# Hybrid attention and pooling mixer followed by a top-four mixture of experts

A Trainium2 kernel in Tile, and a series of changes to it. Each change is traced through the code, then its result is given.

The kernel mixes 256 tokens through attention and pooling branches, normalizes them into `x1`, and routes each token to four of 32 experts. For each expert, matmuls against one-hot slot matrices gather up to 64 tokens into one of the three `xg` buffers. `gemm1` puts gate features in rows 0 to 63 of `hs` and up features in rows 64 to 127; `act_steps` transposes `hs`, adds the bias held in `b1T` and forms `a`; `gemm2` multiplies `a` by `moe_w2`, and `scatter` adds the gated result into PSUM accumulators. Weights stream through rings of 128 by 2048 buffers, `overflow` handles experts with more than 64 tokens under a runtime condition, and the last expert is computed in column pieces that lead into the final normalization. Dependencies tracked on the buffers order the engines, and the pinned engine wrappers keep chosen instructions in program order.

## The inputs

The reference program's inputs, by name, type and shape:

~~~text
x: float32 [1, 256, 1024]
w_in: float32 [1, 1024, 6432]
b_in: float32 [1, 6432]
pool_w: float32 [1, 4, 128, 128]
pool_b: float32 [1, 4, 128]
pool_scale: float32 [1, 512]
cmp_pos: float32 [1, 2, 32, 64]
cmp_w1: float32 [1, 2, 2048, 256]
cmp_b1: float32 [1, 2, 256]
cmp_w2: float32 [1, 2, 256, 64]
cmp_b2: float32 [1, 2, 64]
w_up: float32 [1, 3, 512, 1024]
w_o: float32 [1, 1024, 1024]
ln1_g: float32 [1, 1024]
ln1_b: float32 [1, 1024]
router_w: float32 [1, 1024, 32]
router_b: float32 [1, 32]
moe_w1: float32 [1, 32, 1024, 2048]
moe_b1: float32 [1, 32, 2048]
moe_w2: float32 [1, 32, 1024, 1024]
moe_b2: float32 [1, 32, 1024]
ln2_g: float32 [1, 1024]
ln2_b: float32 [1, 1024]
~~~

## The kernel

This version passes the check below. Parts that the changes do not touch are left out, as marked.

~~~python
from contextlib import ExitStack
import numpy as np
import concourse.bass as bass
import concourse.tile as tile
from concourse import mybir
from concourse.bass import ds
from concourse._compat import with_exitstack
F32 = mybir.dt.float32
F32R = mybir.dt.float32r
BF = mybir.dt.bfloat16
I32 = mybir.dt.int32
U32 = mybir.dt.uint32
AF = mybir.ActivationFunctionType
OP = mybir.AluOpType
AX = mybir.AxisListType
PSUM = bass.MemoryType.PSUM
D = 1024
T = 256
E = 32
FF = 1024
K = 4
SLOTS = 64
ALPHA = 2.0 ** 0.25
EPS = 1e-5
NEG = -1e30
NA = 8
NB = 8
NC = 5
WARM_X = 24, 3, 3, 3, 14
WARM_R = 3, 10, 8
SUMS = 8
MID = 13
LIMIT = 7.0
C_GM = 3360
class Pinned:
    def __init__(self, tc, engine):
        self.tc, self.engine = tc, engine
    def __getattr__(self, name):
        f = getattr(self.engine, name)
        return lambda *a, **k: self.tc.keep_in_program_order(f(*a, **k))
@with_exitstack
def hybrid(ctx: ExitStack, tc: tile.TileContext, A, out, dbg=None):
    nc = tc.nc
    PE, DVE, ACT = Pinned(tc, nc.tensor), Pinned(tc, nc.vector), Pinned(tc, nc.scalar)
    GPS = Pinned(tc, nc.gpsimd)
    A = {n: a[0] for n, a in A.items()}
    def dump(name, src):
        if dbg and name in dbg:
            nc.gpsimd.dma_start(dbg[name], src)
    ring_a = ctx.enter_context(tc.tile_pool(name="ring_a", bufs=NA, side="left"))
    consts = ctx.enter_context(tc.tile_pool(name="consts", bufs=1, side="left"))
# ... lines 52 to 54 left out
    def new_w():
        r = order[turn[0] % len(order)]
        turn[0] += 1
        return rings[r].tile([128, 2048], F32, name="w")
    def load_w(src, k, c):
        v = new_w()[:, :k * c].rearrange("p (k c) -> p k c", k=k)
        i = nc.sync.dma_start(v, src)
        if 'c' in rings:
            tc.keep_in_program_order(i)
        return v
    def split(hi, lo, src, copy=nc.vector.tensor_copy, sub=nc.vector):
        copy(hi, src)
        return sub.tensor_tensor(lo, src, hi.bitcast(F32), op=OP.subtract).ins
    def mm3(p, a, b, first, last, pe=nc.tensor, **kw):
        ah, al = a
        bh, bl = b
        pe.matmul(p, ah, bh, start=first, stop=False, **kw)
        pe.matmul(p, ah, bl, start=False, stop=False, **kw)
        pe.matmul(p, al, bh, start=False, stop=last, **kw)
    ident = consts.tile([128, 128], F32, name="ident")
    ident_b = consts.tile([128, 128], BF, name="ident_b")
    iota_e = consts.tile([128, E], F32, name="iota_e")
    nc.gpsimd.iota(iota_e, pattern=[[1, E]], base=0, channel_multiplier=0,
                   allow_small_or_imprecise_dtypes=True)
    iota_s = consts.tile([128, SLOTS], F32, name="iota_s")
    nc.gpsimd.iota(iota_s, pattern=[[1, SLOTS]], base=1, channel_multiplier=0,
                   allow_small_or_imprecise_dtypes=True)
    before = consts.tile([128, 128], BF, name="before")
    ones_b = consts.tile([128, 128], BF, name="ones_b")
    nc.vector.memset(ones_b, 1.0)
    eps_c = consts.tile([128, 1], F32, name="eps_c")
    nc.vector.memset(eps_c, EPS)
    rws = consts.tile([128, 2, 8, E], F32, name="rws")
    rw, rwg = rws[:, 0], rws[:, 1]
    rb = consts.tile([1, E], F32, name="rb")
    cnts = consts.tile([1, E + 1], I32, name="cnts")
    rbg = cnts[:, :E].bitcast(F32)
    b1T = consts.tile([128, 16, E], F32, name="b1T")
    x1 = consts.tile([128, 2, D], F32, name="x1")
    def statistics(st):
        mv = lp.tile([128, 2], F32, name="bn_mv", bufs=2)
        DVE.bn_aggr(mv, st)
        rs = lp.tile([128, 1], F32, name="rstd", bufs=2)
        ACT.activation(rs, mv[:, 1:2], AF.Sqrt, bias=eps_c, scale=1.0)
        return mv[:, 0:1], rs
    mx = ExitStack()
    lp = ctx.enter_context(tc.tile_pool(name="late", bufs=1, side="right"))
    xp = ctx.enter_context(tc.tile_pool(name="ring_x", bufs=2, side="right", reuse_waits="tile"))
    lw = ExitStack()
    wp = lw.enter_context(tc.tile_pool(name="latew", bufs=1, side="right", reuse_waits="tile"))
    ps = mx.enter_context(tc.tile_pool(name="mixps", bufs=2, space=PSUM))
    ex = ExitStack()
    mp = ex.enter_context(tc.tile_pool(name="early", bufs=1, side="left"))
    mf = ex.enter_context(tc.tile_pool(name="earlyf", bufs=1, side="left"))
    wk = ex.enter_context(tc.tile_pool(name="earlywk", bufs=2, side="left"))
    jp = wk.tile([128, 128], F32, name="jp", tag="pu")
# ... lines 111 to 115 left out
    def mm_tile(cols=256):
        return ps.tile([128, 512], F32, name="mm", bufs=3)[:, :cols]
# ... lines 118 to 123 left out
    def win(*cols):
        w = new_w().rearrange("p (k c) -> p k c", k=8)
        o = 0
        for c0, c1 in cols:
            nc.sync.dma_start(w[:, :, o:o + c1 - c0], wr[:, :, c0:c1])
            o += c1 - c0
        return w
    rows = mp.tile([128, 128], F32, name="rows")
    nc.vector.memset(rows, 0.0)
    nrow = [0]
    def put_rows(src, n):
        r = nrow[0]
        nc.sync.dma_start(rows[r:r + n, :src.shape[-1]], src)
        nrow[0] += n
        return r
    def seg(a, b):
        return A['b_in'][a:b].rearrange("(r c) -> r c", c=128)
    def win_tile():
        return new_w().rearrange("p (k c) -> p k c", k=8)
    def win_part(w, o, c0):
        nc.sync.dma_start(w[:, :, o:o + 128], wr[:, :, c0:c0 + 128])
    w_cmp, w_kd, w_vd = win_tile(), win_tile(), win_tile()
    wgf = mp.tile([128, 8, 32], F32, name="wgf", tag="s1")
    R_A = put_rows(seg(0, 1792), 14)
    win_part(w_cmp, 0, 1024)
    R_POS = put_rows(A['cmp_pos'].rearrange("v (j l) d -> (v j) (l d)", l=2), 32)
    win_part(w_cmp, 128, 1152)
    nrow[0] = 64
    R_F = put_rows(seg(1816, 2840), 8)
    win_part(w_kd, 0, 1280)
    R_G = put_rows(seg(C_GM, C_GM + 3072), 24)
    win_part(w_kd, 128, 1536)
    R_GF = put_rows(A['b_in'][3352:3360].unsqueeze(0), 1)
# ... lines 157 to 160 left out
    R_PB = put_rows(A['pool_b'], 4)
    R_PS = put_rows(A['pool_scale'].rearrange("(r c) -> r c", c=128), 4)
# ... lines 163 to 165 left out
    R_L = put_rows(A['ln1_g'].rearrange("(r c) -> r c", c=128), 8)
    put_rows(A['ln1_b'].rearrange("(r c) -> r c", c=128), 8)
    bv = mf.tile([128, 768], F32, name="bv")
# ... lines 169 to 172 left out
    jp2 = wk.tile([128, T], F32, name="jp2", tag="u")
    nc.gpsimd.iota(jp2, pattern=[[1, T]], base=0, channel_multiplier=-1,
                   allow_small_or_imprecise_dtypes=True)
    negb = mf.tile([128, 128], BF, name="negb")
    nc.vector.tensor_scalar(negb, jp, 0.0, NEG, op0=OP.is_gt, op1=OP.mult)
    tri = mp.tile([128, T], F32, name="tri")
    nc.vector.tensor_scalar(tri, jp2, 0.0, -1.0, op0=OP.is_ge, op1=OP.mult)
    cval = wk.tile([128, 256], F32, name="cval", tag="u")
    nc.gpsimd.iota(cval, pattern=[[-128, 2], [0, 8], [16, 16]], base=31, channel_multiplier=-1,
                   allow_small_or_imprecise_dtypes=True)
    cneg = mp.tile([128, 256], BF, name="cneg")
    nc.vector.tensor_scalar(cneg, cval, 0.0, NEG, op0=OP.is_gt, op1=OP.mult)
    cok = mp.tile([128, 256], F32, name="cok")
    nc.vector.tensor_scalar(cok, cval, 0.0, None, op0=OP.is_le)
    bval = mp.tile([128, 8], F32, name="bval")
    nc.gpsimd.iota(bval, pattern=[[-16, 8]], base=0, channel_multiplier=1,
                   allow_small_or_imprecise_dtypes=True)
    blk = mp.tile([128, 8], F32, name="blk")
    nc.vector.tensor_scalar(blk, bval, 0.0, None, op0=OP.is_ge)
    blk2 = mp.tile([128, 8], F32, name="blk2")
    nc.vector.tensor_scalar(blk2, bval, 16.0, None, op0=OP.is_lt)
    nc.vector.tensor_tensor(blk, blk, blk2, op=OP.mult)
    cnt = mp.tile([128, 16], F32, name="cnt")
    nc.gpsimd.iota(cnt, pattern=[[1, 16]], base=1, channel_multiplier=0,
                   allow_small_or_imprecise_dtypes=True)
    rcnt = mp.tile([128, 16], F32, name="rcnt")
    nc.vector.reciprocal(rcnt, cnt)
    warm_p = ps.tile([128, 512], F32, name="sc", bufs=2)[:, :128]
    def warm0(n):
        for i in range(n):
            PE.matmul(warm_p, ones_b, ones_b, start=(i == 0), stop=(i == n - 1))
    def split_pair(w, k):
        return [w[:, v].rearrange("p (k c) -> p k c", k=k) for v in range(2)]
    def hi_lo(k):
        return split_pair(wp.tile([128, 2, 1024], F32R, name="ws", bufs=3), k)
    xh = xp.tile([128, 8, T], F32R, name="xh", tag="w")
    xl = xp.tile([128, 8, T], F32R, name="xl", tag="w")
# ... lines 210 to 222 left out
    bc = lp.tile([128, 128], F32, name="bc")
    bch = lp.tile([128, 24], F32, name="bch")
    def turn_rows(h, pe, dve):
        r = slice(h * 64, (h + 1) * 64)
        p = mm_tile(64)
        pe.transpose(p, rows[r], ident[r, r])
        dve.tensor_copy(bc[:, r], p)
    def col(r):
        return bc[:, r:r + 1]
    def fm(w, c0, parts=None, pe=None, p=None):
        hi, lo = parts or hi_lo(8)
        if not parts:
# ... lines 235 to 244 left out
        return p
    def tokmajor(w, c0, n, dst, bias, pe=nc.tensor):
        q = 1024 // n
        parts = []
# ... lines 249 to 258 left out
    hps = ps.tile([128, 256], F32, name="hps", tag="pv", bufs=1)
# ... lines 260 to 263 left out
    cmp_p = [fm(None, 0, w0, PE, ps.tile([128, 512], F32, name="ptp", bufs=2)[:, :256])]
    kd_parts = [None, None]
    def kd_split(br):
        kd_parts[br] = hi_lo(8)
        split(*kd_parts[br], w_kd[:, :, br * 128:(br + 1) * 128], ACT.copy, DVE)
    kd_split(0)
    turn_rows(0, PE, DVE)
    cmp_p.append(fm(None, 0, w1, PE, ps.tile([128, 512], F32, name="ptp", bufs=2)[:, :256]))
    kd_split(1)
    for i in range(2):
        p = cmp_p[i]
        kw = mp.tile([128, 16, 2, 16], F32, name=f"kwin{i}", tag="kv2", bufs=2)
        nc.gpsimd.memset(kw, 0.0)
        for g in range(2):
            k2 = wk.tile([128, T], F32, name="k2", tag="u")
# ... lines 279 to 290 left out
    nc3 = mf.tile([72, T], BF, name="nc3")
    nc.gpsimd.memset(nc3, 0.0)
    kd = []
    for br in range(2):
        p = fm(None, 0, kd_parts[br])
        kt = mp.tile([128, 2, T], F32, name=f"kd{br}")
# ... lines 297 to 304 left out
    gt = mp.tile([128, 2, 24], F32, name="gt")
    lf = mp.tile([128, 2, 8], F32, name="lf")
    wgh = mp.tile([128, 8, 32], F32R, name="wgh")
    wgl = mp.tile([128, 8, 32], F32R, name="wgl")
# ... lines 309 to 312 left out
    zT = mp.tile([32, T], F32, name="zT")
    nc.scalar.activation(zT, p, AF.Identity, bias=bc[:32, R_GF:R_GF + 1], scale=1.0)
    vd = mp.tile([128, 2, 2, 128], F32, name="vd")
# ... lines 316 to 320 left out
    z = mp.tile([128, 2, 32], F32, name="z")
# ... lines 322 to 325 left out
    a = mp.tile([128, 2, 8], F32, name="fabs")
# ... lines 327 to 332 left out
    def cmp_load(j2):
        return [load_w(A['cmp_w1'][i].rearrange("(j p) h -> p j h", p=128)[:, j2 * 8:(j2 + 1) * 8, :], 8, 256)
                for i in range(2)]
    def cmp_mm(ws, j2):
        for j in range(8):
            for i in range(2):
                jj = j2 * 8 + j
                o = jj % 2 * 64 + i * 32
                nc.tensor.matmul(hps[o:o + 32, :], kwin[i][:, jj], ws[i][:, j, :], start=(jj < 2), stop=(jj > 13))
    qn = mp.tile([128, 4, T], F32, name="qn")
# ... lines 343 to 350 left out
    nr = wk.tile([40, T], F32, name="nr", tag="u")
# ... lines 352 to 356 left out
    def y_tiles(n):
        ys[n] = split_pair(wp.tile([128, 2, 1024], F32R, name="ys", bufs=2), 4)
        return ys[n]
    nc.sync.dma_start(bv[:, 256:768], A['b_in'][2840:3352].partition_broadcast(128))
    cb1 = mp.tile([64, 256], F32, name="cb1")
    for i in range(2):
        nc.sync.dma_start(cb1[i * 32:(i + 1) * 32, :], A['cmp_b1'][i].partition_broadcast(32))
    cw2 = mp.tile([128, 2, 2, 64], F32, name="cw2")
    for i in range(2):
        nc.sync.dma_start(cw2[:, i], A['cmp_w2'][i].rearrange("(k p) d -> p k d", p=128))
    cb2 = mp.tile([128, 64], F32, name="cb2")
# ... lines 368 to 371 left out
    pw = mp.tile([128, 4, 128], F32, name="pw")
    nc.sync.dma_start(pw, A['pool_w'].rearrange("g c d -> c g d"))
    y_tiles(0)
    gate = [wp.tile([128, T], F32, name=f"gate{j}") for j in range(8)]
    mg = [wp.tile([128, T], F32, name=f"mg{j}") for j in range(8)]
    qf = mf.tile([128, 4, T], F32, name="qf")
    kf = mf.tile([128, 4, T], F32, name="kf")
    vf = mf.tile([128, 2, 512], F32, name="vf")
# ... lines 380 to 394 left out
    def pool_units():
        yh, yl = ys[0]
        sums = []
        for gi in range(4):
# ... lines 399 to 401 left out
            u = wk.tile([128, T], F32, name="pu", bufs=2)
            nc.scalar.activation(u, p, AF.Identity, bias=col(R_A + gi), scale=1.0)
            s = u
            for lv in range(gi + 1):
                sh = 1 << lv
                s2 = wk.tile([128, T], F32, name="us", bufs=4)
# ... lines 408 to 420 left out
    def pool_out(gi, s, yh, yl):
        p = mm_tile(256)
        nc.tensor.matmul(p, pw[:, gi, :], s, start=True, stop=True)
        yf = wk.tile([128, T], F32, name="yf", tag="u")
        nc.vector.tensor_scalar(yf, p, col(R_PB + gi), col(R_PS + gi), op0=OP.add, op1=OP.mult)
        split(yh[:, gi], yl[:, gi], yf)
    def gate_units(n):
        for c in range(4):
            w = win((C_GM + n * 1024 + c * 256, C_GM + n * 1024 + (c + 1) * 256))
            for i in range(2):
                p = fm(w, i * 128)
                j = c * 2 + i
                nc.scalar.activation(gate[j], p, AF.Tanh, bias=bch[:, n * 8 + j:n * 8 + j + 1], scale=0.5)
                if pending:
                    pending.pop()()
                yield
    def load_up(n, h):
        return load_w(A['w_up'][n].rearrange("(k p) d -> p k d", p=128)[:, :, h * 512:(h + 1) * 512], 4, 512)
# ... lines 439 to 460 left out
    def stream_b():
        yield from fox_units()
        yield from pool_units()
        yield from gate_units(0)
        yield from up_units(0)
        done.append(0)
        yield from gate_units(1)
    def cmp_steps():
        hb = wk.tile([64, 256], F32, name="hb", tag="u")
        hu = wk.tile([64, 256], F32, name="hu", tag="pu")
# ... lines 471 to 473 left out
        h3 = wk.tile([64, 256], F32, name="h3", tag="u")
# ... lines 475 to 480 left out
        w2k = mp.tile([128, 2, 2, 64], F32, name="w2k", tag="s1")
# ... lines 482 to 487 left out
        hT = mp.tile([128, 2, 64], F32, name="hT")
# ... lines 489 to 491 left out
        hv = mp.tile([128, 2, 2, 4, 16], F32, name="hv")
# ... lines 493 to 501 left out
        kcb = mp.tile([128, 2, 2, 16], F32, name="kcb")
# ... lines 503 to 507 left out
        vcs = mp.tile([128, 64], F32, name="vcs")
# ... lines 509 to 514 left out
        sp = ps.tile([128, 512], F32, name="sc", bufs=2)[:, :256]
# ... lines 516 to 521 left out
        cm = mp.tile([128, 16], F32, name="cm")
        nc.vector.tensor_reduce(cm, sp3, axis=AX.X, op=OP.max)
        cp = mp.tile([128, 16, 16], F32, name="cp")
        nc.vector.tensor_tensor(cp, sp3, cm.unsqueeze(2).to_broadcast([128, 16, 16]), op=OP.subtract)
        nc.scalar.activation(cp, cp, AF.Exp, scale=0.125)
        cs = mp.tile([128, 16], F32, name="cs")
# ... lines 528 to 539 left out
    vcb = mp.tile([128, 8, 64], F32, name="vcb", tag="kv2", bufs=2)
    ptc = mp.tile([128, T], F32, name="ptc")
    gt4 = gt.rearrange("p t (h b) -> p t h b", b=3)
    COLS = (slice(0, 128), slice(128, 384))
    def score(q, kk, gates, fox):
        S = [ps.tile([128, 512], F32, name="sc", bufs=2) for _ in range(2)]
        P = [wk.tile([128, 384], F32, name="P", bufs=4) for _ in range(2)]
# ... lines 547 to 559 left out
        nm = wk.tile([128, 2, 2], F32, name="nmx", bufs=4)
        sm = wk.tile([128, 2, 2], F32, name="smx", bufs=4)
# ... lines 562 to 579 left out
    def turn_p(P):
        PT = []
        for hp in range(2):
            tp = ps.tile([128, 512], F32, name="ptp", bufs=2)[:, :384]
            for b in range(3):
                nc.tensor.transpose(tp[:, b * 128:(b + 1) * 128], P[hp][:, b * 128:(b + 1) * 128], ident)
            pt = wk.tile([128, 384], F32, name="PT", bufs=2)
            nc.scalar.copy(pt, tp)
            PT.append(pt)
        return PT
    def pv(yps, PT, vv, first):
        for t in range(2):
            for hp in range(2):
                nc.tensor.matmul(yps[hp * 64:(hp + 1) * 64, t * 128:], vv(t, hp), PT[hp][:, 256 * t:256 + 128 * t],
                                 start=(first and t == 0), stop=False, skip_group_check=True)
    def stream_a():
# ... lines 596 to 604 left out
        def sc(job):
            n, i, br = job
            if n == 1:
                return score(qn[:, i], kd[br][:, i // 2], gt4[:, :, 2 * i:2 * i + 2, br + 1], None)
            return score(qf[:, i], kf[:, i], None, 2 * i)
        P = sc(jobs[0])
        yield
        yield
        for m, (n, i, br) in enumerate(jobs):
            Pn = sc(jobs[m + 1]) if m + 1 < len(jobs) else None
            yield
            PT = turn_p(P)
            yield
            if br == 0:
                yps = ps.tile([128, T], F32, name="yps", tag="pv", bufs=1)
# ... lines 620 to 633 left out
            P = Pn
    sel8 = mf.tile([72, 8], BF, name="sel8")
# ... lines 636 to 639 left out
    def units(n):
        for _ in range(n):
            next(b)
# ... lines 643 to 650 left out
    for v in 'bd':
        rings[v] = ctx.enter_context(tc.tile_pool(name=f"ring_{v}", bufs=NB // 2, side="left", reuse_waits="tile"))
# ... lines 653 to 668 left out
    for dt in up_units(2, wu):
        mgh.append(wp.tile([128, T], F32R, name="mgh", tag=f"gate{dt}"))
        mgl.append(wp.tile([128, T], F32R, name="mgl", tag=f"mg{dt - 1}") if dt else
                   lp.tile([128, 1024], F32R, name="mgl", tag="ext")[:, :T])
# ... lines 673 to 675 left out
    def wo_split(k, copy, sub):
        wos[k] = [v.rearrange("p k c -> p (k c)") for v in (y_tiles(3) if k in (0, 1, 4, 5) else hi_lo(1))]
        split(*wos[k], wo[k // 2][:, k % 2], copy, sub)
    def wo_mm(p, t, k, h, first, last, pe=nc.tensor, part=slice(0, 512)):
        s = slice(t * 128, (t + 1) * 128)
        hs = slice(h * 512 + part.start, h * 512 + part.stop)
        mm3(p[h][:, part], (mgh[k][:, s], mgl[k][:, s]), [v[:, hs] for v in wos[k]], first, last, pe, skip_group_check=True)
    stats1 = [lp.tile([128, 4, 6], F32, name=f"stats{t}") for t in range(2)]
    def residual(p, t, h, part=slice(0, 512)):
        c = x1[:, t, h * 512 + part.start:h * 512 + part.stop]
        DVE.scalar_tensor_tensor(c, c, ALPHA, p[h][:, part], op0=OP.mult, op1=OP.add)
    def bn1(t, h, q):
        c = h * 2 + q
        DVE.bn_stats(stats1[t][:, c, :], x1[:, t, c * 256:(c + 1) * 256])
    def center(t, h, s):
        v = x1[:, t, h * 512:(h + 1) * 512]
        DVE.tensor_scalar(v, v, s[0], s[1], op0=OP.subtract, op1=OP.mult)
    def gain(t, h, v, eng=DVE):
        c = slice(h * 512, (h + 1) * 512)
        x = x1[:, t, c]
        eng.tensor_tensor(x, x, gb[:, v, c], op=(OP.mult, OP.add)[v])
    def norm1(t, h, s):
        c = slice(h * 512, (h + 1) * 512)
        v = x1[:, t, c]
        DVE.scalar_tensor_tensor(v, v, s[0], gb[:, 0, c], op0=OP.subtract, op1=OP.mult)
        DVE.scalar_tensor_tensor(v, v, s[1], gb[:, 1, c], op0=OP.mult, op1=OP.add)
    p0 = [mm_tile(512) for _ in range(2)]
    p1 = [ps.tile([128, 512], F32, name="sc", bufs=2) for _ in range(2)]
# ... lines 704 to 710 left out
    ext = lp.tile([128, 1024], F32, name="ext")
    G = lp.tile([128, 2, E], F32, name="G")
    M = lp.tile([128, 2, E], BF, name="M")
    rk = lp.tile([128, 2, E], F32, name="rk")
    tops, hots = [], []
    def turn_x1(t, p, kq):
        for j in range(4):
            k = kq * 4 + j
            PE.transpose(p[:, j * 128:(j + 1) * 128], x1[:, t, k * 128:(k + 1) * 128], ident)
    def logits(p, xT, kq, w, b):
        for k in range(kq * 4, kq * 4 + 4):
            PE.matmul(p, xT[:, k], w[:, k, :], start=(k == 0), stop=False)
        if kq:
            PE.matmul(p, ident[0:1, 0:1].to_broadcast([1, 128]), b, start=False, stop=True)
    def choose(p, t):
        top = lp.tile([128, 8], F32, name="top", bufs=2)
        DVE.max(top, p)
        ix = lp.tile([128, 8], U32, name="ix", bufs=2)
        DVE.max_index(ix, top, p)
        tops.append(top)
        return ix
    def chosen(ix, t):
        oh = lp.tile([128, K, E], F32, name="oh", bufs=2)
        DVE.tensor_tensor(oh, iota_e[:, None, :].to_broadcast([128, K, E]),
                          ix[:, :K].unsqueeze(2).to_broadcast([128, K, E]), op=OP.is_equal)
        with nc.allow_low_precision("zeros and ones"):
            DVE.tensor_reduce(M[:, t, :], oh.rearrange("p k e -> p e k"), axis=AX.X, op=OP.add)
        hots.append(oh)
    def rank(p, t):
        PE.matmul(p, before, M[:, t], start=True, stop=(t == 0))
        if t:
            PE.matmul(p, ones_b, M[:, 0], start=False, stop=True)
        return p
    def ranked(p, t):
        DVE.scalar_tensor_tensor(rk[:, t], p, 1.0, M[:, t], op0=OP.add, op1=OP.mult)
    S = ext[:, 768:1024].rearrange("p (t x s) -> p t x s", t=2, x=2)
    def slots(src, ts, dve=nc.vector):
        n = src.shape[-1]
        sh = [128, ts.stop - ts.start, n, SLOTS]
        return dve.tensor_tensor(S[:, ts, :n], src.unsqueeze(3).to_broadcast(sh),
                                 iota_s[:, None, None, :].to_broadcast(sh), op=OP.is_equal).ins
    def gather(p, t, ks, n, pe=nc.tensor):
        c = n * SLOTS
        for j, k in enumerate(ks):
            i = pe.matmul(p[:, j * c:(j + 1) * c], x1[:, t, k * 128:(k + 1) * 128],
                          S[:, t, :n].rearrange("p x s -> p (x s)"),
                          start=(t == 0 and j == 0), stop=(t == 1 and k == ks[-1]), skip_group_check=True)
        return i.ins
    ACT.activation(lp.tile([128, 1], F32, name="sq0"), eps_c, AF.Sqrt)
# ... lines 760 to 775 left out
    nc.gpsimd.tensor_tensor(rwg, rw, bc[:, R_L:R_L + 8].unsqueeze(2).to_broadcast([128, 8, E]), op=OP.mult)
    halves = [slice(0, 256), slice(256, 512)]
    for part in halves:
        for k in (6, 7):
# ... lines 780 to 788 left out
    late2 = ctx.enter_context(tc.tile_pool(name="late2", bufs=1, side="right", reuse_waits="tile"))
    t2, t1 = [late2.tile([128, 2048], F32, name=v) for v in ("t2", "t1")]
    ring_c = ctx.enter_context(tc.tile_pool(name="ring_c", bufs=NC, side="right", reuse_waits="tile"))
# ... lines 792 to 798 left out
    ps = ctx.enter_context(tc.tile_pool(name="moeps", bufs=1, space=PSUM, reuse_waits="tile"))
    def u_tile():
        return ps.tile([128, 512], F32, name="u", bufs=2)
    def acc_tile(t, h):
        return ps.tile([128, 512], F32, name=f"acc{t}{h}")
    def h_tile(c):
        return ps.tile([128, 512], F32, name=f"h{c}")
    def warm(n):
        for i in range(n):
            PE.matmul(acc[0][0][:, :128], ones_b, ones_b, start=(i == 0), stop=(i == n - 1))
    acc = [[acc_tile(0, h) for h in range(2)], None]
    pg = [u_tile() for _ in range(2)]
    px = [acc_tile(1, kq) for kq in range(2)]
    ph = [h_tile(t) for t in range(2)]
    pl = [p[:, :E] for p in ph]
    ident_a = lp.tile([128, 128], F32, name="ident_a")
    nc.gpsimd.tensor_scalar(ident_a, ident, ALPHA, None, op0=OP.mult)
    def residuals():
        for t in range(2):
            for h in range(2):
                PE.matmul(acc[t][h], ident_a, x1[:, t, h * 512:(h + 1) * 512], start=False, stop=False,
                                 skip_group_check=True)
    xT = ext.rearrange("p (k c) -> p k c", k=8)
    for kq in range(2):
# ... lines 823 to 833 left out
    chosen(choose(pl[0], 0), 0)
    xg = [t2[:, b * 512:(b + 1) * 512].rearrange("p (k s) -> p k s", k=8) for b in range(2)]
    xg.append(rws.rearrange("p v k e -> p (v k e)").rearrange("p (k s) -> p k s", k=8))
    HALF = [range(h * 4, h * 4 + 4) for h in range(2)]
    def spread(e, h, p, copy):
        for x in range(2):
            i = copy(xg[(e + x) % 3][:, h * 4:h * 4 + 4], p.rearrange("p (k x s) -> p k x s", k=4, x=2)[:, :, x])
        return i.ins
    warm(WARM_R[0])
# ... lines 843 to 851 left out
    ranked(rank(ph[0][:, E:2 * E], 0), 0)
    slots(rk[:, 0:1, 0:2], slice(0, 1), DVE)
    for kq in range(2):
        logits(pl[1], xT, kq, rwg, rbg)
# ... lines 856 to 863 left out
    ranked(pr, 1)
    dump('rk', rk)
    last_dve = slots(rk[:, 1:2, 0:2], slice(1, 2), DVE)
    for c in range(2):
        last_pe = gather(pg[c], 1, HALF[c], 2, PE)
        last_act = spread(0, c, pg[c], ACT.copy)
    hs = t1[:, :1024]
    hT = t1[:, 1024:].rearrange("p (j h s) -> p j h s", j=8, h=2)
    wblk = t1[:, 1024:1536]
    a_main = t2[:, 1024:1536].rearrange("p (j s) -> p j s", j=8)
    ys = t2[:, 1536:]
    rows2 = lp.tile([16, 128], F32, name="rows2")
    for v, name in enumerate(('ln2_g', 'ln2_b')):
        tc.keep_in_program_order(nc.sync.dma_start(rows2[v * 8:(v + 1) * 8], A[name].rearrange("(r c) -> r c", c=128)))
    w1v = A['moe_w1'].rearrange("e (k p) f -> e p k f", p=128)
    w2v = A['moe_w2'].rearrange("e (k p) d -> e p k d", p=128)
    def gates_and_counts():
        for t in range(2):
            top, oh = tops[t], hots[t]
            nm = lp.tile([128, 1], F32, name="rnm", bufs=2)
            nc.vector.tensor_scalar(nm, top[:, 0:1], -1.0, None, op0=OP.mult)
            ge = lp.tile([128, K], F32, name="ge", bufs=2)
            gs = lp.tile([128, 1], F32, name="gs", bufs=2)
            nc.scalar.activation(ge, top[:, :K], AF.Exp, bias=nm, accum_out=gs)
            nc.vector.reciprocal(gs, gs)
            nc.vector.tensor_scalar(ge, ge, gs, None, op0=OP.mult)
            nc.vector.tensor_tensor(oh, oh, ge.unsqueeze(2).to_broadcast([128, K, E]), op=OP.mult)
            nc.vector.tensor_reduce(G[:, t, :], oh.rearrange("p k e -> p e k"), axis=AX.X, op=OP.add)
        dump('G', G)
        p = u_tile()[:1, :E]
        for t in range(2):
            nc.tensor.matmul(p, ones_b[:, 0:1], M[:, t, :], start=(t == 0), stop=(t == 1))
        nc.vector.tensor_copy(cnts[:, :E], p)
        nc.vector.tensor_reduce(cnts[:, E:], p, axis=AX.X, op=OP.max)
    def find(e, h, p):
        for t in range(2):
            gather(p, t, HALF[h], 2, PE)
        spread(e, h, p, nc.scalar.copy)
    def find_one(src, dst):
        slots(src, slice(0, 2))
        p = u_tile()
        for t in range(2):
            gather(p, t, range(8), 1)
        nc.scalar.copy(dst, p.rearrange("p (k s) -> p k s", k=8))
    SG = ext[:, 512:768].rearrange("p (t d s) -> p t d s", t=2, d=2)
    def weigh(gsrc, x):
        for t in range(2):
            nc.gpsimd.tensor_tensor(SG[:, t], S[:, t, x:x + 1].to_broadcast([128, 2, SLOTS]),
                                    gsrc[:, t].unsqueeze(2).to_broadcast([128, 2, SLOTS]), op=OP.mult)
    def turn_slots(buf, p):
        gT = ext[:, buf * T:(buf + 1) * T]
        for t in range(2):
            PE.transpose(p[:, t * 128:(t + 1) * 128], SG[:, t].rearrange("p d s -> p (d s)"), ident)
        nc.scalar.copy(gT, p[:, :T])
        return gT
    def gemm1(xg, w1):
        hp = [h_tile(c) for c in range(2)]
        for k, c, half in w1.order:
            PE.matmul(hp[c][half * 64:(half + 1) * 64], xg[:, k],
                             w1(k, half * 2 + c), start=(k == 0), stop=(k == 7), skip_group_check=True)
        nc.scalar.copy(hs[:, :512], hp[0])
        nc.vector.tensor_copy(hs[:, 512:], hp[1])
    class Weights:
        def __init__(self, e, one=False):
            self.e, self.one = e, one
            self.order = ([(k, c, half) for c in range(2) for half in range(2) for k in range(8)] if one else
                          [(k, c, half) for k in range(8) for c in range(2) for half in range(2)])
        def block(self, name, k, c):
            nc.sync.dma_start(wblk, A[name][ds(self.e, 1), k * 128:(k + 1) * 128, c * 512:(c + 1) * 512]
                              .rearrange("e p f -> p (e f)"))
            return wblk
    class First(Weights):
        def load(self):
            self.w = [load_w(w1v[self.e][:, k:k + 1, :], 1, 2048) for k in range(8)]
            return self
        def __call__(self, k, c):
            if self.one:
                return self.block('moe_w1', k, c)
            return self.w[k][:, 0, c * 512:(c + 1) * 512]
    class Second(Weights):
        def load(self):
            self.w = [load_w(w2v[self.e][:, 2 * q:2 * q + 2, :], 2, 1024) for q in range(4)]
            return self
        def __call__(self, k, c):
            if self.one:
                return self.block('moe_w2', k, c)
            return self.w[k // 2][:, k % 2, c * 512:(c + 1) * 512]
    def act_steps(bias, a, g=None, banks=None):
        bv = bias.rearrange("p (h j) -> p j h", h=2)
        pieces = [slice(q * 4, (q + 1) * 4) for q in range(2)]
        js = slice(0, 8)
        if g is not None:
            js = slice(2 * g, 2 * g + 2)
            pieces = [js]
        for i, piece in enumerate(pieces):
            n = piece.stop - piece.start
            p = (banks[i] if banks else u_tile())[:, :n * 128]
            for j in range(n):
                c = (piece.start + j) * 128
                PE.transpose(p[:, j * 128:(j + 1) * 128], hs[:, c:c + 128], ident)
            nc.vector.tensor_tensor(hT[:, piece], p.rearrange("p (j h s) -> p j h s", j=n, h=2),
                                    bv[:, piece, :].unsqueeze(3).to_broadcast([128, n, 2, SLOTS]), op=OP.add)
        yield
        gate, up = hT[:, js, 0, :], hT[:, js, 1, :]
        nc.vector.tensor_scalar(gate, gate, LIMIT, None, op0=OP.min)
        sg = hs[:, js.start * 128:js.start * 128 + (js.stop - js.start) * 64].rearrange("p (j s) -> p j s", s=64)
        nc.scalar.activation(sg, gate, AF.Sigmoid, scale=1.702)
        nc.vector.tensor_scalar(up, up, LIMIT, -LIMIT, op0=OP.min, op1=OP.max)
        nc.vector.tensor_tensor(sg, sg, gate, op=OP.mult)
        nc.vector.scalar_tensor_tensor(a[:, js], up, 1.0, sg, op0=OP.add, op1=OP.mult)
    def act(*args, **kw):
        for _ in act_steps(*args, **kw):
            pass
        return args[1]
    def gemm2(a, w2):
        yp = u_tile()
        for k, c, half in w2.order:
            if c == 0:
                PE.matmul(yp[half * 64:(half + 1) * 64, :], a[:, k], w2(k, half),
                                 start=(k == 0), stop=(k == 7), skip_group_check=True)
        nc.scalar.copy(ys, yp)
    def scatter(gT, first=False):
        for t in range(2):
            for half in range(2):
                r = slice(half * 64, (half + 1) * 64)
                PE.matmul(acc[t][half], gT[r, t * 128:(t + 1) * 128], ys[r, :],
                                 start=first, stop=False,
                                 skip_group_check=True)
    def gated_biases(b2r):
        p = u_tile()[:E, :T]
        for t in range(2):
            PE.transpose(p[:, t * 128:(t + 1) * 128], G[:, t, :], ident)
        GT = lp.tile([E, T], F32, name="GT")
        nc.vector.tensor_copy(GT, p)
        for t in range(2):
            for h in range(2):
                PE.matmul(acc[t][h], GT[:, t * 128:(t + 1) * 128], b2r[:, h * 512:(h + 1) * 512],
                                 start=False, stop=False, skip_group_check=True)
    def overflow():
        most = nc.values_load(cnts[0:1, E:E + 1], min_val=0, max_val=T)
        with tc.If(most > SLOTS):
            with tc.For_i(0, E, 1) as ei:
                ce = nc.values_load(cnts[0:1, ds(ei, 1)], min_val=0, max_val=T)
                with tc.If(ce > SLOTS):
                    be = lp.tile([128, 16], F32, name="be")
                    nc.vector.tensor_copy(be.unsqueeze(2), b1T[:, :, ds(ei, 1)])
                    gev = lp.tile([128, 2, 1], F32, name="gev")
                    nc.vector.tensor_copy(gev, G[:, :, ds(ei, 1)])
                    rke = lp.tile([128, 2, 1], F32, name="rke")
                    nc.vector.tensor_copy(rke, rk[:, :, ds(ei, 1)])
                    for _ in range(1, T // SLOTS):
                        nc.vector.tensor_scalar(rke, rke, float(SLOTS), None, op0=OP.subtract)
                        find_one(rke, xg[0])
                        weigh(gev, 0)
                        gT = turn_slots(0, u_tile())
                        gemm1(xg[0], First(ei, True))
                        a = act(be, xg[1])
                        gemm2(a, Second(ei, True))
                        scatter(gT)
            slots(rk[:, :, MID + 1:MID + 3], slice(0, 2))
            for h in range(2):
                find(MID + 1, h, u_tile())
    def norm_rows():
        gb2 = new_w().rearrange("p (r c) -> p r c", c=128)
        for q in range(4):
            p = u_tile()
            for j in range(4):
                r = q * 4 + j
                nc.tensor.matmul(p[:, j * 128:(j + 1) * 128], ident[:16, r:r + 1].to_broadcast([16, 128]), rows2,
                                 start=(j == 0), stop=(j == 3), skip_group_check=True)
            nc.scalar.copy(gb2[:, q * 4:(q + 1) * 4], p.rearrange("p (j c) -> p j c", j=4))
        return [gb2[:, i * 8:(i + 1) * 8].rearrange("p r c -> p (r c)") for i in range(2)]
    def gates(e):
        return G[:, :, e:e + 1]
    prev = gT = late = None
    for e in range(E - 1):
        buf, odd = e % 2, e % 2 == 1
        if e == E - 3:
            g2, b2 = norm_rows()
        w1 = First(e).load()
        if 0 < e < E - 2:
            w2 = Second(e - 1).load()
        if e == SUMS:
            b2r = new_w()[:E, :D]
            nc.sync.dma_start(b2r, A['moe_b2'])
        if e:
            weigh(gates(e), buf)
            if odd:
                slots(rk[:, :, e + 1:e + 3], slice(0, 2))
        gemm1(xg[e % 3], w1)
        if e == 0:
            p = u_tile()
            for c in range(4):
                PE.transpose(p[:, c * 128:(c + 1) * 128], b1r[:, c * 128:(c + 1) * 128], ident)
            nc.scalar.copy(b1T.rearrange("p (q c) e -> p c q e", q=4), p.rearrange("p (c q e) -> p c q e", c=4, q=4))
            with tc.issue_after(last_pe), tc.issue_after(last_act), tc.issue_after(last_dve):
                acc[1] = [acc_tile(1, h) for h in range(2)]
                gates_and_counts()
            weigh(gates(0), 0)
            gT = turn_slots(0, u_tile())
            a = act(b1T[:, :, e], a_main)
        elif e < E - 2:
            if late:
                scatter(*late)
                late = None
            a = xg[e % 3] if e == E - 3 else a_main
            steps = act_steps(b1T[:, :, e], a, banks=[u_tile(), h_tile(0)])
            next(steps)
            if odd:
                find(e + 1, 0, h_tile(1))
            else:
                gT = turn_slots(buf, h_tile(1))
            gemm2(prev[0], w2)
            for _ in steps:
                pass
            if odd:
                gT = turn_slots(buf, h_tile(0))
                find(e + 1, 1, u_tile())
            late = prev[1], e == 1
            if e == SUMS:
# ... lines 1084 to 1087 left out
            if e == E - 3:
                scatter(*late)
                gemm2(a, Second(e).load())
        else:
            a = act(b1T[:, :, e], a_main)
            scatter(prev[1])
            gT = turn_slots(buf, u_tile())
            weigh(gates(E - 1), 1)
            gTn = turn_slots(1 - buf, u_tile())
            gemm2(a, Second(e).load())
        prev = (a, gT)
        if e == MID:
            scatter(*late)
            late = None
            overflow()
    banks = [h_tile(c) for c in range(2)]
    for g in range(4):
        hp = banks[g % 2][:, g // 2 * 256:(g // 2 + 1) * 256]
        for k2 in range(2):
            w = new_w().rearrange("p (k h c) -> p k h c", k=4, h=2)
            for h in range(2):
                nc.sync.dma_start(w[:, :, h], w1v[E - 1][:, k2 * 4:(k2 + 1) * 4, h * FF + g * 256:h * FF + (g + 1) * 256])
            for k in range(4):
                for h in range(2):
                    PE.matmul(hp[h * 64:(h + 1) * 64], xg[(E - 1) % 3][:, k2 * 4 + k], w[:, k, h],
                              start=(k2 == k == 0 and g < 2), stop=(k2 == 1 and k == 3), skip_group_check=True)
            if k2 == 0:
                if g:
                    act(b1T[:, :, E - 1], a_main, g - 1)
                else:
                    scatter(prev[1])
        nc.scalar.copy(hs[:, g * 256:(g + 1) * 256], hp)
    act(b1T[:, :, E - 1], a_main, 3)
    a, gT = a_main, gTn
    st = [lp.tile([128, 8, 6], F32, name=f"st{t}") for t in range(2)]
    cuts = [0, 256, 512, 768, 896, 1024]
    def add_columns(c0, c1):
        b = c0 // 512
        cb = slice(c0 % 512, c0 % 512 + c1 - c0)
        for t in range(2):
            PE.matmul(acc[t][b][:, cb], gT[:, t * 128:(t + 1) * 128], ys[:, cb], start=False, stop=True,
                      skip_group_check=True)
        for q in range(c0 // 128, c1 // 128):
            for t in range(2):
                nc.vector.bn_stats(st[t][:, q], acc[t][b][:, q % 4 * 128:(q % 4 + 1) * 128])
    before_last = None
    for c0, c1 in zip(cuts, cuts[1:]):
        w = new_w()[:, :8 * (c1 - c0)].rearrange("p (k c) -> p k c", k=8)
        nc.sync.dma_start(w, w2v[E - 1][:, :, c0:c1])
        yp = u_tile()[:, :c1 - c0]
        for k in range(4):
            for h in range(2):
                PE.matmul(yp[h * 64:(h + 1) * 64], a[:, h * 4 + k], w[:, h * 4 + k],
                          start=(k == 0), stop=(k == 3), skip_group_check=True)
        nc.scalar.copy(ys[:, c0 % 512:c0 % 512 + c1 - c0], yp)
        if before_last:
            add_columns(*before_last)
        before_last = (c0, c1)
    add_columns(*before_last)
    ov = out[0].rearrange("(t p) d -> p t d", p=128)
    stats = [statistics(st[t]) for t in range(2)]
    nm = lp.tile([128, 1], F32, name="nm")
    def norm2(t, h, tail=None):
        (mu, rs), c = stats[t], slice(h * 512, (h + 1) * 512)
        d = x1[:, t, c]
        out_q = nc.sync
        if tail is None:
            out_q = nc.scalar
            ACT.activation(d, acc[t][h], AF.Identity, bias=nm, scale=rs)
            nc.gpsimd.tensor_tensor(d, d, g2[:, c], op=OP.mult)
            nc.gpsimd.tensor_tensor(d, d, b2[:, c], op=OP.add)
        else:
            DVE.scalar_tensor_tensor(d, acc[t][h], mu, g2[:, c], op0=OP.subtract, op1=OP.mult)
            tail()
            DVE.scalar_tensor_tensor(d, d, rs, b2[:, c], op0=OP.mult, op1=OP.add)
        out_q.dma_start(ov[:, t, c], d)
    def scales():
        for _, rs in stats:
            DVE.reciprocal(rs, rs)
        DVE.scalar_tensor_tensor(nm, stats[0][0], -1.0, stats[0][1], op0=OP.mult, op1=OP.mult)
# ... lines 1168 to 1171 left out
_INS = ['x', 'w_in', 'b_in', 'pool_w', 'pool_b', 'pool_scale', 'cmp_pos', 'cmp_w1', 'cmp_b1', 'cmp_w2', 'cmp_b2',
        'w_up', 'w_o', 'ln1_g', 'ln1_b', 'router_w', 'router_b', 'moe_w1', 'moe_b1', 'moe_w2', 'moe_b2',
        'ln2_g', 'ln2_b']
_OUTS = [((1, T, D), 'float32')]
def kernel(**inputs):
# ... lines 1177 to 1180 left out
    for name in _INS:
        a = np.ascontiguousarray(inputs[name])
        arrays[f"in_{name}_dram"] = a
        args[name] = nc.dram_tensor(f"in_{name}_dram", a.shape, mybir.dt.from_np(a.dtype), kind="ExternalInput").ap()
    o = nc.dram_tensor("out_0_dram", _OUTS[0][0], F32, kind="ExternalOutput").ap()
# ... lines 1186 to 1190 left out
~~~

## The check

Each version is built for the chip and then run in the instruction-level simulator with its race detector on. The run must end, and the outputs must be finite and agree with the reference within bounds. A version can fail by a data race (a PSUM bank conflict among them), a semaphore race, a deadlock, NaN or inf, wrong values, a read of memory that it has not written, or a refusal by the build. The simulator fills memory that was never written with NaN and refuses most reads of bytes that still belong to an earlier tile. Tile gives a tile its slot at its first write; tiles of one tag take their slots in the order in which the code first writes them, while other ready work may be reordered; a deadlock over slots is found when the kernel is built.

## Change 1, to the kernel above

~~~diff
--- before.py
+++ after.py
@@ -876,7 +876,9 @@
     for v, name in enumerate(('ln2_g', 'ln2_b')):
         tc.keep_in_program_order(nc.sync.dma_start(rows2[v * 8:(v + 1) * 8], A[name].rearrange("(r c) -> r c", c=128)))
     w1v = A['moe_w1'].rearrange("e (k p) f -> e p k f", p=128)
-    w2v = A['moe_w2'].rearrange("e (k p) d -> e p k d", p=128)
+    w2v = A['moe_w2'].rearrange("e (q p r) d -> e p q r d", p=128, r=2)
+    def pair(v, j):
+        return v[:, j // 2 * 256:(j // 2 + 1) * 256].rearrange("p (c r) -> p r c", r=2)[:, j % 2]
     def gates_and_counts():
         for t in range(2):
             top, oh = tops[t], hots[t]
@@ -942,7 +944,7 @@
             return self.w[k][:, 0, c * 512:(c + 1) * 512]
     class Second(Weights):
         def load(self):
-            self.w = [load_w(w2v[self.e][:, 2 * q:2 * q + 2, :], 2, 1024) for q in range(4)]
+            self.w = [load_w(w2v[self.e][:, q], 2, 1024) for q in range(4)]
             return self
         def __call__(self, k, c):
             if self.one:
@@ -959,8 +961,7 @@
             n = piece.stop - piece.start
             p = (banks[i] if banks else u_tile())[:, :n * 128]
             for j in range(n):
-                c = (piece.start + j) * 128
-                PE.transpose(p[:, j * 128:(j + 1) * 128], hs[:, c:c + 128], ident)
+                PE.transpose(p[:, j * 128:(j + 1) * 128], pair(hs, piece.start + j), ident)
             nc.vector.tensor_tensor(hT[:, piece], p.rearrange("p (j h s) -> p j h s", j=n, h=2),
                                     bv[:, piece, :].unsqueeze(3).to_broadcast([128, n, 2, SLOTS]), op=OP.add)
         yield
@@ -1133,7 +1134,8 @@
     before_last = None
     for c0, c1 in zip(cuts, cuts[1:]):
         w = new_w()[:, :8 * (c1 - c0)].rearrange("p (k c) -> p k c", k=8)
-        nc.sync.dma_start(w, w2v[E - 1][:, :, c0:c1])
+        for r in range(2):
+            nc.sync.dma_start(w[:, r::2], w2v[E - 1][:, :, r, c0:c1])
         yp = u_tile()[:, :c1 - c0]
         for k in range(4):
             for h in range(2):
~~~

The change interleaves the `moe_w2` rows of `w2v` in pairs and makes `act_steps` transpose the matching strided columns of `hs` through `pair`. Two things are to be checked: whether `b1T` supplies each row of `hT` with the bias of the feature that `pair` places there, and whether `block('moe_w2', k, c)` delivers rows in the feature order of `a` inside `overflow`.

`gemm1` leaves feature f in column f of `hs`, gate in rows 0 to 63 and up in rows 64 to 127. `pair(hs, j)` selects columns 256*(j // 2) + 2p + j % 2, so partition p of `hT[:, j]` holds that feature. `b1T` is still filled from `b1r[:, c * 128:(c + 1) * 128]`: the copy places row q*32 + e, column c*128 + p, at index q*4 + c, which `bv` reads as h*8 + j. That is the bias of feature 128j + p.

The two numbers agree only at p = 0 for even j and at p = 127 for odd j. Partition 1 of block 0 holds feature 2 and receives the bias of feature 1. In every block 127 of 128 partitions get another feature's bias.

`block('moe_w2', k, c)` fetches rows 128k + p against features 256*(k // 2) + 2p + k % 2 in `a[:, k]`, a second fault. It sits under `with tc.If(most > SLOTS):`, reached only at e = 13, whereas the bias add runs unconditionally from expert 0. Every expert's hidden values are wrong.

Verdict: it gives wrong values.

Result: the version gave wrong values.

~~~text
output 0 (1, 256, 1024): relative error 6.797e-02 (under 2e-2 is asked for); farthest at (0, 213, 330): -7.6276373863220215 for -4.999298572540283
~~~

## Change 2, to the kernel above

~~~diff
--- before.py
+++ after.py
@@ -876,7 +876,9 @@
     for v, name in enumerate(('ln2_g', 'ln2_b')):
         tc.keep_in_program_order(nc.sync.dma_start(rows2[v * 8:(v + 1) * 8], A[name].rearrange("(r c) -> r c", c=128)))
     w1v = A['moe_w1'].rearrange("e (k p) f -> e p k f", p=128)
-    w2v = A['moe_w2'].rearrange("e (k p) d -> e p k d", p=128)
+    w2v = A['moe_w2'].rearrange("e (q p r) d -> e p q r d", p=128, r=2)
+    def pair(v, j):
+        return v[:, j // 2 * 256:(j // 2 + 1) * 256].rearrange("p (c r) -> p r c", r=2)[:, j % 2]
     def gates_and_counts():
         for t in range(2):
             top, oh = tops[t], hots[t]
@@ -929,8 +931,12 @@
             self.order = ([(k, c, half) for c in range(2) for half in range(2) for k in range(8)] if one else
                           [(k, c, half) for k in range(8) for c in range(2) for half in range(2)])
         def block(self, name, k, c):
-            nc.sync.dma_start(wblk, A[name][ds(self.e, 1), k * 128:(k + 1) * 128, c * 512:(c + 1) * 512]
-                              .rearrange("e p f -> p (e f)"))
+            cs = slice(c * 512, (c + 1) * 512)
+            if name == 'moe_w1':
+                src = A[name][ds(self.e, 1), k * 128:(k + 1) * 128, cs]
+            else:
+                src = w2v[ds(self.e, 1), :, k // 2, k % 2, cs]
+            nc.sync.dma_start(wblk, src.rearrange("e p f -> p (e f)"))
             return wblk
     class First(Weights):
         def load(self):
@@ -942,7 +948,7 @@
             return self.w[k][:, 0, c * 512:(c + 1) * 512]
     class Second(Weights):
         def load(self):
-            self.w = [load_w(w2v[self.e][:, 2 * q:2 * q + 2, :], 2, 1024) for q in range(4)]
+            self.w = [load_w(w2v[self.e][:, q], 2, 1024) for q in range(4)]
             return self
         def __call__(self, k, c):
             if self.one:
@@ -959,8 +965,7 @@
             n = piece.stop - piece.start
             p = (banks[i] if banks else u_tile())[:, :n * 128]
             for j in range(n):
-                c = (piece.start + j) * 128
-                PE.transpose(p[:, j * 128:(j + 1) * 128], hs[:, c:c + 128], ident)
+                PE.transpose(p[:, j * 128:(j + 1) * 128], pair(hs, piece.start + j), ident)
             nc.vector.tensor_tensor(hT[:, piece], p.rearrange("p (j h s) -> p j h s", j=n, h=2),
                                     bv[:, piece, :].unsqueeze(3).to_broadcast([128, n, 2, SLOTS]), op=OP.add)
         yield
@@ -1054,7 +1059,7 @@
         if e == 0:
             p = u_tile()
             for c in range(4):
-                PE.transpose(p[:, c * 128:(c + 1) * 128], b1r[:, c * 128:(c + 1) * 128], ident)
+                PE.transpose(p[:, c * 128:(c + 1) * 128], pair(b1r, c), ident)
             nc.scalar.copy(b1T.rearrange("p (q c) e -> p c q e", q=4), p.rearrange("p (c q e) -> p c q e", c=4, q=4))
             with tc.issue_after(last_pe), tc.issue_after(last_act), tc.issue_after(last_dve):
                 acc[1] = [acc_tile(1, h) for h in range(2)]
@@ -1133,7 +1138,8 @@
     before_last = None
     for c0, c1 in zip(cuts, cuts[1:]):
         w = new_w()[:, :8 * (c1 - c0)].rearrange("p (k c) -> p k c", k=8)
-        nc.sync.dma_start(w, w2v[E - 1][:, :, c0:c1])
+        for r in range(2):
+            nc.sync.dma_start(w[:, r::2], w2v[E - 1][:, :, r, c0:c1])
         yp = u_tile()[:, :c1 - c0]
         for k in range(4):
             for h in range(2):
~~~

The change interleaves the `moe_w2` rows in pairs through `w2v`, and applies the matching order to the `hs` transposes, `b1T`, `block` and the last expert's loads. Two things are to be checked: whether `pair(b1r, c)` gives `b1T` the feature order of `pair(hs, ...)` in every quarter, and whether `block` and the `w[:, r::2]` loads put each `moe_w2` row against its feature in `a`.

`pair(hs, j)` takes columns 256*(j // 2) + 2p + j % 2. The copy into `b1T` writes row q*32 + e of `b1r` to index q*4 + c, and `pair(b1r, c)` makes its column 256*(c // 2) + 2p + c % 2 of quarter q. With j = 4*(q % 2) + c, the quarter adds 512*(q % 2), and 256*(j // 2) equals 512*(q % 2) + 256*(c // 2), while j % 2 equals c % 2. All four quarters therefore carry the order of `hT`. For the last expert, blocks 2g and 2g + 1 read just the 256 columns of `hs` copied for g.

In `w2v`, row 256q + 2p + r lies at [p, q, r]. `Second` returns `self.w[k // 2][:, k % 2, ...]`, and `block` reads `w2v[ds(self.e, 1), :, k // 2, k % 2, cs]`: both give row 256*(k // 2) + 2p + k % 2, the feature in `a[:, k]`. The two `w[:, r::2]` loads fill blocks 2q + r with the same rows, the even blocks from one and the odd from the other, so all eight are written once before the matmuls read `w[:, h * 4 + k]`.

Verdict: it passes the check.

Result: the version passed the check.

## Change 3, on top of change 2

~~~diff
--- before.py
+++ after.py
@@ -965,7 +965,8 @@
             n = piece.stop - piece.start
             p = (banks[i] if banks else u_tile())[:, :n * 128]
             for j in range(n):
-                PE.transpose(p[:, j * 128:(j + 1) * 128], pair(hs, piece.start + j), ident)
+                c = (piece.start + j) * 128
+                PE.transpose(p[:, j * 128:(j + 1) * 128], hs[:, c:c + 128], ident)
             nc.vector.tensor_tensor(hT[:, piece], p.rearrange("p (j h s) -> p j h s", j=n, h=2),
                                     bv[:, piece, :].unsqueeze(3).to_broadcast([128, n, 2, SLOTS]), op=OP.add)
         yield
~~~

The change makes `act_steps` transpose consecutive 128-column blocks of `hs` in place of the strided columns chosen by `pair`. Two things are to be checked: whether the features in `hT[:, piece]` are those whose biases `b1T` holds at the same block and partition, and whether the feature order of `a` matches the `moe_w2` rows read through `w2v` in `gemm2` and the last expert's loop.

`hs[:, c:c + 128]` with `c = (piece.start + j) * 128` puts feature 128j + p on partition p of block j of `hT`. In the version it starts from, `b1T` is filled through `pair(b1r, c)`, so block j, partition p holds the bias of feature 256*(j // 2) + 2p + j % 2. For j = 0, partition 1 adds the bias of feature 2 to feature 1. The indices coincide only at p = 0 for even j and p = 127 for odd j, so 127 of 128 partitions in each block receive a foreign bias.

The elementwise steps keep each feature in place, so `a[:, k]` holds features 128k + p. `Second` loads `w2v[self.e][:, q]` and returns `self.w[k // 2][:, k % 2, ...]`, which is row 256*(k // 2) + 2p + k % 2 on partition p; the `w[:, r::2]` loads give the last expert the same rows. The contraction in `gemm2` pairs partition with partition, so feature 1 is multiplied by row 2, feature 127 by row 254.

The bias add comes first, since `act_steps` precedes each expert's contraction with `moe_w2`. The contraction is a second fault, and both occur for all 32 experts without condition, so the accumulated outputs are wrong.

Verdict: it gives wrong values.

Result: the version gave wrong values.

~~~text
output 0 (1, 256, 1024): relative error 3.275e-01 (under 2e-2 is asked for); farthest at (0, 233, 591): 2.6220028400421143 for 16.209129333496094
~~~
